# A change to a kernel

A Trainium2 kernel in Tile for eight cores. Each change is traced through the code before it is run; then its result is given, and at the end why.

## The inputs

From the reference program:

~~~python
D_MODEL = 1024
BATCH = 1
SEQ = 128
DEPTH = 2
DEC_BATCH = 1
DEC_SEQ = 1024
PAST_LEN = 128
GRID_W = 64
N_HEADS = 8
N_KV_HEADS = 2
HEAD_DIM = 64
ATTN_WIDTH = N_HEADS * HEAD_DIM
KV_WIDTH = N_KV_HEADS * HEAD_DIM
POOL_WIDTH = D_MODEL - ATTN_WIDTH
POOL_WINDOWS = (2, 4, 8, 16)
N_POOL_GROUPS = len(POOL_WINDOWS)
POOL_GROUP = POOL_WIDTH // N_POOL_GROUPS
FOURIER_WIDTH = D_MODEL // 4
N_FOURIER_GROUPS = 4
FOURIER_GROUP = FOURIER_WIDTH // N_FOURIER_GROUPS
CONV_WIDTH = D_MODEL - FOURIER_WIDTH
CONV_K = 3
D_FF = 2816
FFN_CONV_K = 3
ROPE_THETA = 10000.0
Q_BLOCK = 128
LN_EPS = 1e-6
RMS_EPS = 1e-6
N_EVEN = (DEPTH + 1) // 2
N_ODD = DEPTH // 2
N_ATTN_LAYERS = N_EVEN
IN_EVEN = ATTN_WIDTH + 2 * KV_WIDTH + POOL_WIDTH
IN_ODD = 3 * CONV_WIDTH + FOURIER_WIDTH
DEEPNORM_ALPHA = (2 * DEPTH) ** 0.25
DEEPNORM_BETA = (8 * DEPTH) ** -0.25
kernel_name = 'hybrid_diffusion_prefix_trunk_step'
_drawn_inputs = setup_float32
def setup_float32(seed: int = 0) -> dict:
    key = jax.random.key(0)
    ks = iter(jax.random.split(key, 32))
    def nrm(shape, scale):
        return jax.random.normal(next(ks), shape, jnp.float32) * scale
    D = D_MODEL
    return {
        'x_prompt': nrm((BATCH, SEQ, D), 1.0),
        'x_sample': nrm((DEC_BATCH, DEC_SEQ, D), 1.0),
        'cache_k': nrm((DEC_BATCH, N_ATTN_LAYERS, PAST_LEN, N_KV_HEADS, HEAD_DIM), 1.0),
        'cache_v': nrm((DEC_BATCH, N_ATTN_LAYERS, PAST_LEN, N_KV_HEADS, HEAD_DIM), 1.0),
        'c': nrm((DEC_BATCH, D), 1.0),
        'c_ctx': nrm((D,), 1.0),
        'w_ada': nrm((DEPTH, D, 6 * D), D ** -0.5),
        'b_ada': nrm((DEPTH, 6 * D), 0.02),
        'w_in_even': nrm((N_EVEN, D, IN_EVEN), D ** -0.5),
        'q_norm_g': 1.0 + nrm((N_EVEN, HEAD_DIM), 0.02),
        'k_norm_g': 1.0 + nrm((N_EVEN, HEAD_DIM), 0.02),
        'w_pool': nrm((N_EVEN, N_POOL_GROUPS, POOL_GROUP, POOL_GROUP), POOL_GROUP ** -0.5),
        'pool_scale': 1.0 + nrm((N_EVEN, POOL_WIDTH), 0.02),
        'w_in_odd': nrm((N_ODD, D, IN_ODD), D ** -0.5),
        'conv_w': nrm((N_ODD, CONV_K, CONV_WIDTH), CONV_K ** -0.5),
        'conv_b': nrm((N_ODD, CONV_WIDTH), 0.02),
        'w_out': nrm((DEPTH, D, D), D ** -0.5 * DEEPNORM_BETA),
        'w_up': nrm((DEPTH, D, 2 * D_FF), D ** -0.5),
        'ffn_conv_w': nrm((DEPTH, FFN_CONV_K, D_FF), FFN_CONV_K ** -0.5),
        'ffn_conv_b': nrm((DEPTH, D_FF), 0.02),
        'w_down': nrm((DEPTH, D_FF, D), D_FF ** -0.5 * DEEPNORM_BETA),
        'ln_g': 1.0 + nrm((DEPTH, 2, D), 0.02),
        'ln_b': nrm((DEPTH, 2, D), 0.02),
    }
def setup_float32(seed=0):
    import zlib
    import numpy as np
    out = dict(_drawn_inputs(seed))
    spreads = {}
    factors = {'cache_k': 8.0,
     'cache_v': 8.0,
     'q_norm_g': 8.0,
     'pool_scale': 25.532,
     'conv_b': 8.0,
     'ffn_conv_b': 8.0}
    for name, (base, spread) in spreads.items():
        noise = np.random.default_rng([zlib.crc32(name.encode()), seed]).standard_normal(out[name].shape)
        drawn = base * np.exp(spread * noise) if base else spread * noise
        out[name] = __import__('jax').numpy.asarray(drawn.astype(out[name].dtype))
    for name, factor in factors.items():
        out[name] = (out[name] * factor).astype(out[name].dtype)
    return out
def setup_inputs():
    return {k: jnp.asarray(v).astype(jnp.bfloat16) for k, v in setup_float32(0).items()}
~~~

## The kernel

This version passes the check below. Parts that the changes do not touch are left out, as marked.

~~~python
import math
from contextlib import ExitStack
import ml_dtypes
import numpy as np
from concourse import bass, mybir
from concourse.libnrt import (
    PhysicalAddress,
    get_dma_mask_from_physical,
    logical_to_physical_core_id,
)
from concourse.kernels.custom_comms.operand import DstId, remote_transfer
BF = mybir.dt.bfloat16
# ... lines 13 to 15 left out
AX = mybir.AxisListType
ds = bass.ds
NP_BF = ml_dtypes.bfloat16
ALL = [list(range(8))]
ALPHA = 4.0 ** 0.25
NT = 144
# ... lines 22 to 29 left out
def _consts():
    ident = np.eye(128)
# ... lines 32 to 96 left out
def kernel(tc, ins, outs):
    nc = tc.nc
    y_prompt, y_sample, out_k, out_v = outs
    pid = nc.partition_id()
    par = pid % 2
# ... lines 102 to 106 left out
    with es:
        P = es.enter_context(tc.sbuf_pool(name="persist", bufs=1))
        W = es.enter_context(tc.sbuf_pool(name="weights", bufs=1))
        T = es.enter_context(tc.sbuf_pool(name="temps", bufs=2))
# ... lines 111 to 113 left out
        def mm(tag=None):
            if tag is None:
                bank[0] = (bank[0] + 1) % 8
                tag = "mb" if split_banks[0] and bank[0] in (1, 4, 7) else "mm"
            return PS.tile([128, 512], F32, name=tag, tag=tag, bufs=5 if tag == "mm" else 3)
# ... lines 119 to 124 left out
        def warm(n, dep):
            w = mm()
            in_order([dep] + [nc.tensor.matmul(w[:], ident, ck[:, 0:512], start=True, stop=True) for _ in range(n)])
        loads = []
        def load(out, in_, eng=None, pace=True):
            i = (eng or nc.sync).dma_start(out=out, in_=in_)
            if pace:
                if len(loads) >= 3:
                    tc.add_manual_dep(
                        i.ins, loads[-3].ins.name,
                        mybir.DependencyInfo(mybir.DependencyClass.Sync, mybir.DependencyReason.DATA),
                        reason="pace weight loads",
                    )
                loads.append(i)
            return i
        V, A, G, E = nc.vector, nc.scalar, nc.gpsimd, nc.tensor
# ... lines 141 to 146 left out
        ident, perm = ck[:, 0:128], ck[:, 128:256]
# ... lines 148 to 155 left out
        win0 = W.tile([128, 8, 1280], BF, name="win0", tag="B")
# ... lines 157 to 180 left out
        cTv = cT[:].rearrange("p (c k) -> p k c", c=2)
        ada = P.tile([128, 96, 2], F32, name="ada")
        def ada_mine(nm, w, nblk):
            p = mm()
            pv = p[:, 0:2 * nblk].rearrange("p (b c) -> p b c", c=2)
            for j in range(nblk):
                for k in range(8):
                    E.matmul(pv[:, j, :], w[:, k, j * 128:j * 128 + 128], cTv[:, k, :], start=(k == 0), stop=(k == 7))
            mine = P.tile([128, 2 * nblk], F32, name=f"ada_m{nm}")
            return mine, V.tensor_copy(mine[:], p[:, 0:2 * nblk])
        def gather(ev, mine):
            with tc.collective(replica_groups=ALL, shared_outs=[ev[:]], sems=1) as c:
                (rs,) = c.sems
                inc = c.remote_dma_broadcast_einops(ev[:], mine[:], remote_sem=rs, repeat="R p f -> S p R f")
                c.wait_inc(rs, inc, acquire=[ev[:]])
# ... lines 196 to 198 left out
        def after(i, dep):
            tc.add_manual_dep(
                i.ins, dep.ins.name,
                mybir.DependencyInfo(mybir.DependencyClass.Sync, mybir.DependencyReason.DATA), reason="behind the exchange")
            return i
# ... lines 204 to 208 left out
        bn_t = tab[:, 256:1408].rearrange("p (t g n) -> p t g n", t=2, g=4)
# ... lines 210 to 221 left out
        def load_out(l, tag, dep=None):
# ... lines 223 to 225 left out
            if dep is not None:
                after(i, dep)
            if l == 0:
                for half in range(2):
                    load(w[half * 64:half * 64 + 64, 0:4, :], d[half * 256:half * 256 + 256, :].rearrange("(j p) c -> p j c", p=64))
            else:
# ... lines 232 to 238 stand in the diff
                pr = [None, None]
# ... lines 240 to 254 stand in the diff
        front = ExitStack()
        front.enter_context(tc.manual_schedule(engines={mybir.EngineType.PE, mybir.EngineType.DVE}))
        xh1 = P.tile([128, 1024], BF, name="xh1", tag="xh1")
        xh2 = P.tile([48, 1024], BF, name="xh2", tag="mT")
        prm = P.tile([128, 3, 128], F32, name="prm")
# ... lines 260 to 298 left out
        b_ada_t = P.tile([128, 96], F32, name="b_ada_t")
        V.tensor_copy(b_ada_t[:], pt[:, 0:96])
        ln_apply(xh2, x2, 48, 1)
        u0 = P.tile([128, 8, 176], BF, name="u0", tag="u")
# ... lines 303 to 319 left out
        def mod_v(k):
            V.tensor_scalar(u0[:, k, 0:128], pa[:, k, :], mod(0, 1, k, 0), mod(0, 0, k, 0), op0=ALU.mult, op1=ALU.add)
        for k in (0, 1, 3, 4, 6):
            A.activation(u0[:, k, 0:128], pa[:, k, :], ACT.Identity, scale=mod(0, 1, k, 0), bias=mod(0, 0, k, 0))
        small_mod(0, 32, 1)
        for k in (2, 5, 7):
            mod_v(k)
        pt = param_rows(0, 128)
        V.tensor_copy(prm[:, 0, 96:128], pt[:, 96:128])
        pscale = prm[:, 0, 96:100]
        convw = prm[:, 0, 100:118]
        convb = prm[:, 0, 118:124]
        kg = prm[:, 0, 125:126]
# ... lines 333 to 341 stand in the diff
                n = self.n
                sq = T.tile([128, 288], BF, name="rsq", tag="rsq")
                A.activation(sq[:, 0:n], p[:, 0:n], ACT.Square)
                ms = mm()
                E.matmul(ms[:, 0:n], blkones, sq[:, 0:n], start=True, stop=True)
# ... lines 347 to 353 stand in the diff
                kn = T.tile([128, 288], BF, name="rkn", tag="rkn")
                V.scalar_tensor_tensor(kn[:, 0:n], self.p[:, 0:n], self.g, rst[:, 0:n], op0=ALU.mult, op1=ALU.mult)
                self.kn = kn
                return kn
            def rope(self):
                nb = self.nb
                knv = self.kn[:, 0:nb * NT].rearrange("p (b n) -> p b n", n=NT)[:, :, 0:128]
                pr = mm()
                prv = pr[:, 0:nb * 128].rearrange("p (b n) -> p b n", n=128)
                E.matmul(prv, perm, knv, start=True, stop=True)
                t1 = T.tile([128, 2, 128], BF, name="rt1", tag="rt1")
                t2 = T.tile([128, 2, 128], BF, name="rt2", tag="rt2", bufs=1)
                cb = cos_t.unsqueeze(1).broadcast_to([128, nb, 128])
                sb = sin_t.unsqueeze(1).broadcast_to([128, nb, 128])
# ... lines 368 to 380 stand in the diff
            for k in range(8):
                c0 = 768 + g * 128
                E.matmul(pp[:, 0:176], win0[:, k, c0:c0 + 128], u0[:, k, :], start=(k == 0), stop=(k == 7))
            return pp
        qg = [P.tile([128, 4, 128], BF, name=f"qg{g}") for g in range(2)]
# ... lines 386 to 389 left out
        def q_finish(b2, rq, t1, t2):
            for hh in range(2):
                sl = slice(hh * 64, hh * 64 + 64)
                qv = qg[b2][0:64].rearrange("p (b e) n -> p b e n", e=2)[:, :, hh, :]
                i = V.tensor_tensor(qv[:, :, 0:128], t1[sl, :, :], t2[sl, :, :], op=ALU.add)
                qpv = qp[b2][0:64].rearrange("p (b e n) -> p b e n", e=2, n=16)[:, :, hh, :]
                V.tensor_copy(qpv, rq.kn[sl, 0:288].rearrange("p (b n) -> p b n", n=NT)[:, :, 128:144])
            return i
        pk = mm()
        for k in (0, 1, 2, 3, 4, 5, 6, 7):
            E.matmul(pk[:, 0:NT], win0[:, k, 512:640], u0[:, k, 0:NT], start=(k == 0), stop=(k == 7))
# ... lines 401 to 420 stand in the diff
        rq0.norm()
# ... lines 422 to 428 stand in the diff
        r1_ = rq1.rope()
        q_finish(1, rq1, *r1_)
        pp3 = pool_proj(3)
        A.activation(pT[:, 2, :], pp2[:, 0:176], ACT.Copy)
        A.activation(pT[:, 3, :], pp3[:, 0:176], ACT.Copy)
        after(load(wada2[:, :, 0:256], ins["w_ada"][0, :, ds(pid * 512 + 2048, 256)].rearrange("(k p) c -> p k c", p=128)), kv_i)
        load(wada2[:, :, 256:512], ins["w_ada"][0, :, ds(pid * 512 + 2304, 256)].rearrange("(k p) c -> p k c", p=128))
        for kh in range(3):
# ... lines 437 to 446 left out
        vaug = P.tile([128, 10, 2, 128], BF, name="vaug", tag="e2")
        G.memset(vaug[:, :, 0, 64:128], 1.0)
        G.memset(vaug[:, :, 1, 0:64], 1.0)
        ctxk = P.tile([128, 2, 128], BF, name="ctxk")
# ... lines 451 to 456 left out
        kp = P.tile([128, 2, 128], BF, name="kp")
        vpT = P.tile([128, 128], BF, name="vpT")
# ... lines 459 to 464 left out
        def s_ctx(g):
            pcx = mm("mb")
            for j in range(4):
                E.matmul(pcx[:, j * 128:j * 128 + 128], qg[g][0:128, j, 0:128], ctxk[0:128, g, :], start=True, stop=True)
# ... lines 469 to 475 stand in the diff
            E.matmul(pp[0:64, 0:128], qp[g][0:128, :], kp[0:128, g, :], start=True, stop=True)
            V.tensor_reduce(mxp[:, g:g + 1], pp[0:64, 0:128], axis=AX.X, op=ALU.max)
        def max_cols(g):
            gs = slice(g * 4, g * 4 + 4)
            V.tensor_reduce(mxs[:, gs], mx3[:, gs, :], axis=AX.X, op=ALU.max)
            V.tensor_scalar(mng[:, gs], mxs[:, gs], -1.0, None, op0=ALU.mult)
# ... lines 482 to 488 left out
        def max_row_prompt(g):
            V.tensor_scalar(mnp[:, g:g + 1], mxp[:, g:g + 1], -1.0, None, op0=ALU.mult)
            pm2 = mm()
            E.matmul(pm2[0:1, 0:64], mnp[:, g:g + 1], ident[0:64, 0:64], start=True, stop=True)
            V.tensor_copy(qp[g][64:65, :], pm2[0:1, 0:64])
# ... lines 494 to 499 stand in the diff
        def pool_out(g):
            po = mm()
            E.matmul(po[:, 0:NT], za[:, g, :], bn_t[:, 0, g, :], start=True, stop=False)
            E.matmul(po[:, 0:NT], zb[:, g, :], bn_t[0:48, 1, g, :], start=False, stop=True)
            A.activation(mT[:, 4 + g, :], po[:, 0:NT], ACT.Copy, scale=pscale[:, g:g + 1])
        pza = mm()
        for g in range(4):
            E.matmul(pza[:, g * 128:g * 128 + 128], pT[:, g, 0:128], wpool[:, g, :], start=True, stop=True)
# ... lines 508 to 532 stand in the diff
        E.transpose(pc[:, 128:256], vpT[:], ident)
        A.activation(okv[:].rearrange("p a n -> p (a n)"), pc[:, 0:256], ACT.Copy)
        for g in range(2):
# ... lines 536 to 542 stand in the diff
            return pt
        def pv_tile(po, g, kt, pt):
            E.matmul(po[:], vaug[:, kt, g, :], pt[:], start=(kt == 0), stop=(kt == 8))
        def normalise(g, po):
            o0, s0 = (0, 64) if g == 0 else (64, 0)
            rc = T.tile([128, 512], F32, name="rc", tag="rc", bufs=1)
            for h in range(2):
                hs = slice(h * 256, h * 256 + 256)
                A.activation(rc[o0:o0 + 64, hs], po[s0:s0 + 64, hs], ACT.Ln)
                A.activation(rc[o0:o0 + 64, hs], rc[o0:o0 + 64, hs], ACT.Exp, scale=-1.0)
                V.tensor_tensor(
                    mT[o0:o0 + 64, h * 2:h * 2 + 2, 0:128], po[o0:o0 + 64, hs].rearrange("p (j n) -> p j n", j=2),
                    rc[o0:o0 + 64, hs].rearrange("p (j n) -> p j n", j=2), op=ALU.mult)
        def prompt_attention(g):
# ... lines 557 to 561 left out
            po = mm()
            E.matmul(po[:, 0:64], vaug[:, 9, g, :], pt[:], start=True, stop=True)
            rc = T.tile([128, 64], F32, name="rc2", tag="rc2", bufs=1)
# ... lines 565 to 569 left out
        po = mm()
        last = None
        for kt in range(4):
            pt = st_tile(0, kt)
            s_chunk(1, *chunks.pop(0))
# ... lines 575 to 598 stand in the diff
        G.tensor_copy(ident_f[:], ident)
        lg = prm[:, 2, 0:32].rearrange("p (i k) -> p i k", k=8)
        lb = prm[:, 2, 32:64].rearrange("p (i k) -> p i k", k=8)
# ... lines 602 to 609 left out
            G.tensor_scalar(lnc[:, :, :, j], kcs[:, src], f / 1024, None, op0=ALU.mult)
        for j in (0, 4):
            G.memset(lnc[:, :, :, j], 1 / 1024)
        for kt in range(4, 9):
            pt = st_tile(0, kt)
            if chunks:
                s_chunk(1, *chunks.pop(0))
            pv_tile(po, 0, kt - 1, last)
            last = pt
            if kt == 5:
                max_cols(1)
            if kt == 6:
# ... lines 622 to 630 stand in the diff
            pt = st_tile(1, kt)
# ... lines 632 to 650 stand in the diff
        G.tensor_tensor(lnk[:, 5, :], ksum[:, 3, :], ksum[:, 3, :], op=ALU.mult)
        G.tensor_tensor(lnk[:, 5, :], ksum[:, 4, :], lnk[:, 5, :], op=ALU.subtract)
        G.tensor_scalar(lnk[:, 5, :], lnk[:, 5, :], 0.0, 1e-6, op0=ALU.max, op1=ALU.add)
        lna = P.tile([128, 2, 4, 8], F32, name="lna")
        G.tensor_scalar(lna[:], prm[:, 2, 0:64].rearrange("p (a i k) -> p a i k", a=2, k=8), ALPHA, None, op0=ALU.mult)
# ... lines 656 to 662 stand in the diff
            G.tensor_tensor(Fc[:, li, :, :, 1], scv, lb[:, li, :].unsqueeze(2).broadcast_to([128, 8, 2]), op=ALU.mult)
# ... lines 664 to 674 stand in the diff
        coefr = P.tile([96, 144], BF, name="coefr")
        front.close()
# ... lines 677 to 680 left out
        def send(c, sem, plan):
            for arm in tc.SwitchCoreId([mybir.EngineType.Pool], n=128):
# ... lines 683 to 685 left out
                for d, s, t, n, ph in sorted(items, key=lambda it: bin(get_dma_mask_from_physical(arm.pa.phys, it[4])).count("1")):
# ... lines 687 to 689 left out
                    tr.append(remote_transfer(dst_ids=[DstId(rid=pa.rid, pnc=pa.pnc)], dma_engine_mask=m, remote_sem=sem.sem, src=s, dst=t))
                c.remote_dma_fused(tr)
        split_banks[0] = True
        last_stat = [None]
# ... lines 694 to 709 left out
        vv = lambda: T.tile([128, 2], F32, name="lnv", tag="lnv", bufs=24)
        def rstd(v, bias, power, out=None):
            l_ = vv()
            nc.scalar.activation(l_[:], v, ACT.Ln, bias=bias)
            r_ = vv() if out is None else out
            nc.scalar.activation(r_[:], l_[:], ACT.Exp, scale=power)
            return r_
# ... lines 717 to 726 stand in the diff
            stt, tt = nc.vector.scalar_tensor_tensor, nc.vector.tensor_tensor
            v1 = vv()
            stt(v1[:], m, -1.0, m, op0=ALU.mult, op1=ALU.mult)
            tt(v1[:], v1[:], S1, op=ALU.add)
# ... lines 731 to 749 left out
            R = vv()
# ... lines 751 to 780 left out
        def residual(li, y, r1, mr1, alx):
# ... lines 782 to 786 left out
            for h in range(2):
                hs = slice(h * 4, h * 4 + 4)
# ... lines 789 to 798 left out
        def out_proj(l, mT, alx, li):
# ... lines 800 to 812 left out
            for m in range(8):
                if m not in ps:
                    ps[m] = mm()
                    part(m, 0, n1)
# ... lines 817 to 822 stand in the diff
            nc.vector.tensor_copy(eg[:, :, 1:2], uo[:, :, ds(par * 15 + 128, 1)])
            upeer = P.tile([128, 8, NT], BF, name=f"upeer{l}", tag="upeer")
# ... lines 825 to 830 left out
            with tc.collective(replica_groups=ALL, shared_outs=[upeer[:], ueL[:], ueR[:]], sems=1, alternate_barrier_sems=True) as c:
                (rs,) = c.sems
                send(c, rs, plan)
                c.wait_inc(rs, 16, acquire=[upeer[:], ueL[:], ueR[:]])
# ... lines 835 to 838 left out
            def gmm(p, b, s):
                ci, off = b // 4, (b % 4) * 128
# ... lines 841 to 845 left out
                gmm(early[b], b, 0)
            nc.vector.tensor_copy(U[:, :, 1, 1:129], upeer[:, :, 0:128])
# ... lines 848 to 853 stand in the diff
                e1 = T.tile([128, 8, 4], BF, name="e1", tag="e1")
                nc.vector.tensor_scalar(e1[:, :, 0:2], ueL[:], mL[:, 6 + s:7 + s], None, op0=ALU.mult)
                nc.vector.scalar_tensor_tensor(U[:, :, s, 0:131:130], oth[:, :, 127:144:16], last, e1[:, :, 0:2], op0=ALU.mult, op1=ALU.add)
                nc.vector.tensor_scalar(e1[:, :, 2:4], ueR[:], mL[:, 8 + s:9 + s], None, op0=ALU.mult)
                nc.vector.scalar_tensor_tensor(U[:, :, s, 129:148:18], oth[:, :, 0:129:128], first, e1[:, :, 2:4], op0=ALU.mult, op1=ALU.add)
            h = P.tile([128, 11, 2, NT], BF, name="h", tag="e1")
            for b in range(11):
                ci, off = b // 4, (b % 4) * 128
# ... lines 862 to 875 left out
                nc.vector.scalar_tensor_tensor(t0[:, 1:295], pa[:, 2:296], wv(2), t0[:, 1:295], op0=ALU.mult, op1=ALU.add)
                sl = T.tile([128, 2, 148], BF, name="fsl", tag="fsl")
                nc.scalar.activation(sl[:].rearrange("p s n -> p (s n)")[:, 1:295], t0[:, 1:295], ACT.Silu)
                pgv = pg[:, 0:288].rearrange("p (s n) -> p s n", s=2)
                nc.vector.tensor_tensor(h[:, b, :, 0:128], sl[:, :, 1:129], pgv[:, :, 0:128], op=ALU.mult)
# ... lines 881 to 887 stand in the diff
            ps = P.tile([128, 8, NT], BF, name=f"psend{l}", tag="mT")
            pr_ = P.tile([128, 8, NT], BF, name=f"precv{l}", tag="upeer")
# ... lines 890 to 896 left out
            with tc.collective(replica_groups=ALL, shared_outs=[pr_[:]], sems=1, alternate_barrier_sems=True) as c:
                (rs,) = c.sems
                send(c, rs, lambda r: [(r ^ 1, ps[:], pr_[:], 16)])
                c.wait_inc(rs, 16, acquire=[pr_[:]])
            if l == 1:
                return finish(h, pr_, alx)
            y, sq, ygs = act_tile("y", "y"), act_tile("sq", "lsq"), act_tile("ygs", "ygs")
            st = stats_begin()
# ... lines 905 to 911 stand in the diff
                down(held[m], m, 0, False)
                for q in cl:
                    close(q)
            return y, ygs, st
        y, ygs, st = out_proj(0, mT, alx, 0)
# ... lines 917 to 926 left out
        def late_loads(dep):
            for wt, o, c0, n in W1:
                for q0 in range(0, n, 256):
                    i = load(wt[:, :, o + q0:o + q0 + 256], win1_d[:, :, c0 + q0:c0 + q0 + 256])
                    if dep is not None:
                        after(i, dep)
                        dep = None
            load(tabb[:], tb_d[ds(pid, 1)].rearrange("o p (k c) -> p (o k) c", k=8))
            load_out(1, "out")
        tabb = W.tile([128, 8, 256], BF, name="tabb", tag="wada1")
        y, ygs, st = ffn(0, u, alx, y, r1, mr1, lambda y, ygs: pair_scale(1, y, ygs))
# ... lines 938 to 945 stand in the diff
        mine2 = P.tile([128, 312], BF, name="f_mine")
        pf = mm()
# ... lines 948 to 952 left out
        nc.scalar.activation(mine2[:, 0:288], pf[:, 0:288], ACT.Copy)
        for i in range(6):
            ph, pc = mm(), mm()
            for k in range(8):
# ... lines 957 to 963 stand in the diff
        e2 = mine2[:, 288:312].rearrange("p (i e) -> p i e", e=4)
        nc.vector.tensor_copy(e2[:, :, 0:2], hcx[:, :, 1:132:130])
        nc.vector.tensor_copy(e2[:, :, 2:4], hcx[:, :, 128:147:18])
        ev2 = P.tile([128, 8, 312], BF, name="f_all", tag="e2")
        with tc.collective(replica_groups=ALL, shared_outs=[ev2[:]], sems=1) as c:
            (rs_,) = c.sems
            inc = c.remote_dma_broadcast_einops(ev2[:], mine2[:], remote_sem=rs_, repeat="R p f -> S p R f")
            c.wait_inc(rs_, inc, acquire=[ev2[:]])
# ... lines 972 to 978 left out
        for i in range(6):
# ... lines 980 to 982 left out
            nc.scalar.activation(bg[:, i, :], pb[:, 0:NT], ACT.Copy)
        edL = ev2[:, ds((pid + 7) % 8, 1), 288:312].rearrange("p o (i e) -> p (o i) e", e=4)
# ... lines 985 to 991 stand in the diff
            V.tensor_tensor(dst, dst, ee[:, e], op=ALU.add)
        mT = P.tile([128, 8, NT], BF, name="mT1", tag="mT")
        for i in range(0, 6, 3):
            V.tensor_tensor(mT[:, i:i + 3, 0:128], cv[:, i:i + 3, 1:129], bg[:, i:i + 3, 0:128], op=ALU.mult)
            V.tensor_tensor(mT[:, i:i + 3, 128:144], cv[:, i:i + 3, 131:147], bg[:, i:i + 3, 128:144], op=ALU.mult)
# ... lines 997 to 1007 left out
        for b in range(2):
            At = T.tile([128, 288], BF, name="fA", tag="fA")
            nc.scalar.activation(At[:], pAs[b][:, 0:288], ACT.Copy)
            po = mm()
# ... lines 1012 to 1023 left out
        ya = [ob[h][:, 0:8, :] for h in range(2)]
        yp = [ob[0][:, 8 + h, :] for h in range(2)]
# ... lines 1026 to 1030 left out
        def finish(h, pr_, alx):
            y, sq, yg = act_tile("y", "y"), act_tile("sq", "lsq"), act_tile("ygs", "ygs")
            with tc.collective(replica_groups=ALL, shared_outs=[ya[0], ya[1], yp[0], yp[1]], sems=3, alternate_barrier_sems=True) as c:
                for q, (t0, t1) in enumerate(GROUPS):
# ... lines 1035 to 1037 left out
                    po = [mm(), mm()]
                    prev = [None]
                    held = {}
# ... lines 1041 to 1044 left out
                    def close(m):
# ... lines 1046 to 1051 left out
                        chain(E.matmul(stp[0:n, 0:1], y[:, m, t0:t1], lnc[:, 3, m, 0:1], start=(m == 0), stop=False))
                        chain(E.matmul(stp[0:n, 4:5], sq[:, m, t0:t1], lnc[:, 3, m, 0:1], start=False, stop=(m == 7)))
                        i = E.matmul(po[m // 4][0:n, (m % 4) * 128:(m % 4) * 128 + 128], yg[:, m, t0:t1], ident, start=(m % 4 == 0), stop=False)
                        chain(i)
                    def down(m):
# ... lines 1057 to 1063 stand in the diff
                            close(m - lag)
                    for m in range(8 - lag, 8):
                        close(m)
                    st = T.tile([128, 5], F32, name="sst1", tag="sst")
# ... lines 1068 to 1074 left out
                    A.activation(cf[0:n, 1:2], l_[0:n, 0:1], ACT.Exp, scale=0.5)
                    A.activation(r_[0:n, 0:1], l_[0:n, 0:1], ACT.Exp, scale=-0.5)
                    pc = mm()
                    E.matmul(pc[0:2, 0:n], cf[0:n, :], ident[0:n, 0:n], start=True, stop=True)
                    cfr = T.tile([2, 128], BF, name="cfr", tag="cfr")
# ... lines 1080 to 1086 stand in the diff
                    plans = [[(0, 0), (0, 1)]] if q == 0 else [[(1, 0)], [(1, 1)]]
                    for items in plans:
                        sem = c.sems[0 if q == 0 else 1 + items[0][1]]
                        for arm in tc.SwitchCoreId([mybir.EngineType.Pool], n=128):
# ... lines 1091 to 1096 left out
                            for q_, hf in items:
# ... lines 1098 to 1100 left out
                                for src, dst, ne in parts:
                                    e = pick(mask, ne)
                                    mask &= ~e
                                    tr.append(remote_transfer(dst_ids=to, dma_engine_mask=e, remote_sem=sem.sem, src=src, dst=dst))
                            c.remote_dma_fused(tr)
                            if r == 0:
                                acq = [t for q_, hf in items for t in ([ya[hf][64 * q_:64 * q_ + 64]] + ([yp[hf]] if q_ else []))]
                                c.wait_inc(sem, 64, acquire=acq)
# ... lines 1109 to 1117 stand in the diff
~~~

## The check

Each version is built for the chip and then run in the instruction-level simulator with its race detector on. The run must end, and the outputs must be finite and agree with the reference within bounds. A version can fail by a data race, a semaphore race, a deadlock, NaN or inf, wrong values, a read of memory that it has not written, or a refusal by the build. The simulator fills memory that was never written with NaN and refuses most reads of bytes that still belong to an earlier tile. Tile gives a tile its slot at its first write; tiles of one tag take their slots in the order in which the code first writes them, while other ready work may be reordered; a deadlock over slots is found when the kernel is built.

## Change 1, to the kernel above

~~~diff
--- before.py
+++ after.py
@@ -232,7 +232,7 @@
                 load(w[:, 0:4, :], d[0:512, :].rearrange("(k p) c -> p k c", p=128))
             wout[l] = w
         CH = ((0, 512), (512, 512), (1024, 384))
-        def load_up(l):
+        def load_up(l, dep=None):
             d = ins["w_up"][l].rearrange("(k p) c -> p k c", p=128)
             ws = []
             for ci, (c0, n) in enumerate(CH):
@@ -240,15 +240,21 @@
                 for s in (1, 0):
                     w = W.tile([128, 8, n], BF, name=f"wup{l}_{ci}_{s}", tag=f"up{ci}{s}")
                     for kh in range(2):
-                        load(w[:, kh * 4:kh * 4 + 4, :], d[:, kh * 4:kh * 4 + 4, ds(par * 1408 + (s * 2816 + c0), n)])
+                        i = load(w[:, kh * 4:kh * 4 + 4, :], d[:, kh * 4:kh * 4 + 4, ds(par * 1408 + (s * 2816 + c0), n)])
+                        if dep is not None:
+                            after(i, dep)
+                            dep = None
                     pr[s] = w
                 ws.append(pr)
             wup[l] = ws
-        def load_dn(l, tag):
+        def load_dn(l, tag, dep=None):
             w = W.tile([128, 11, 1024], BF, name=f"wdn{l}", tag=tag)
             d = ins["w_down"][l].rearrange("(k p) c -> p k c", p=128)
             for k0, k1 in ((0, 2), (2, 4), (4, 6), (6, 8), (8, 10), (10, 11)):
-                load(w[:, k0:k1, :], d[:, k0:k1, :])
+                i = load(w[:, k0:k1, :], d[:, k0:k1, :])
+                if dep is not None:
+                    after(i, dep)
+                    dep = None
             wdn[l] = w
         wada2 = W.tile([128, 8, 1280], BF, name="wada2", tag="A")
         win1_d = ins["w_in_odd"][0].rearrange("(k p) c -> p k c", p=128)
@@ -333,9 +339,14 @@
         qg8 = P.tile([128, 1], F32, name="qg8")
         V.tensor_scalar(qg8[:], prm[:, 0, 124:125], 0.125, None, op0=ALU.mult)
         small_mod(32, 48, 0)
-        mine = P.tile([128, 432], BF, name="kv_mine")
-        G.memset(mine[64:128, 0:288], 0.0)
-        G.memset(mine[64:65, 0:288], 1.0)
+        KP = 80
+        minek = P.tile([KP, 288], BF, name="k_mine")
+        minev = P.tile([128, 144], BF, name="v_mine")
+        evk = P.tile([128, 8, 288], BF, name="k_all", tag="e1")
+        evv = P.tile([128, 8, 144], BF, name="v_all", tag="evv")
+        G.memset(minek[64:KP, :], 0.0)
+        G.memset(minek[64:65, :], 1.0)
+        G.memset(evk[64:128], 0.0)
         class Rms:
             def __init__(self, p, nb, g):
                 self.p, self.nb, self.n, self.g = p, nb, nb * NT, g
@@ -347,7 +358,7 @@
                 self.ms = ms
             def norm(self):
                 n = self.n
-                lnv = T.tile([128, 288], F32, name="rln", tag="rln", bufs=1)
+                lnv = T.tile([128, 288], F32, name="rln", tag="rc", bufs=1)
                 A.activation(lnv[:, 0:n], self.ms[:, 0:n], ACT.Ln, bias=eps[:])
                 rst = T.tile([128, 288], F32, name="rst", tag="rst", bufs=1)
                 A.activation(rst[:, 0:n], lnv[:, 0:n], ACT.Exp, scale=-0.5)
@@ -368,13 +379,10 @@
                 V.tensor_tensor(t1[:, 0:nb, :], knv, cb, op=ALU.mult)
                 V.tensor_tensor(t2[:, 0:nb, :], prv, sb, op=ALU.mult)
                 return t1, t2
-        def q_proj(b2):
-            pq = mm()
-            for b in range(2):
-                for k in range(8):
-                    c0 = (b2 * 2 + b) * 128
-                    E.matmul(pq[:, b * NT:b * NT + NT], win0[:, k, c0:c0 + 128], u0[:, k, 0:NT], start=(k == 0), stop=(k == 7))
-            return pq
+        def q_half(pq, b2, b):
+            for k in range(8):
+                c0 = (b2 * 2 + b) * 128
+                E.matmul(pq[:, b * NT:b * NT + NT], win0[:, k, c0:c0 + 128], u0[:, k, 0:NT], start=(k == 0), stop=(k == 7))
         pT = P.tile([128, 4, 176], BF, name="pT", tag="pT")
         def pool_proj(g):
             pp = mm("mb")
@@ -401,20 +409,28 @@
         pv = mm()
         for k in range(8):
             E.matmul(pv[:, 0:128], u0[:, k, 0:128], win0[:, k, 640:768], start=(k == 0), stop=(k == 7))
+        rk = Rms(pk, 1, kg)
         for k in range(8):
             E.matmul(pv[:, 128:144], win0[:, k, 640:768], u0[:, k, 128:144], start=(k == 0), stop=(k == 7))
-        rk = Rms(pk, 1, kg)
-        V.tensor_copy(mine[:, 288:432], pv[:, 0:144])
-        pq0 = q_proj(0)
         kn = rk.norm()
+        V.tensor_copy(minev[:], pv[:, 0:144])
+        pq0 = mm()
+        q_half(pq0, 0, 0)
         t1, t2 = rk.rope()
+        q_half(pq0, 0, 1)
         for g in range(2):
             sl = slice(g * 64, g * 64 + 64)
-            V.tensor_tensor(mine[0:64, g * 144:g * 144 + 128], t1[sl, 0, :], t2[sl, 0, :], op=ALU.add)
-            V.tensor_copy(mine[0:64, g * 144 + 128:g * 144 + 144], kn[sl, 128:144])
-        ev = P.tile([128, 8, 432], BF, name="kv_all", tag="e1")
-        gather(ev, mine)
-        pq1 = q_proj(1)
+            V.tensor_tensor(minek[0:64, g * 144:g * 144 + 128], t1[sl, 0, :], t2[sl, 0, :], op=ALU.add)
+            kv_i = V.tensor_copy(minek[0:64, g * 144 + 128:g * 144 + 144], kn[sl, 128:144])
+        with tc.collective(replica_groups=ALL, shared_outs=[evk[0:KP], evv[:]], sems=2) as c:
+            ka, va = c.sems
+            ik = c.remote_dma_broadcast_einops(evk[0:KP], minek[:], remote_sem=ka, repeat="R p f -> S p R f")
+            iv = c.remote_dma_broadcast_einops(evv[:], minev[:], remote_sem=va, repeat="R p f -> S p R f")
+            c.wait_inc(ka, ik, acquire=[evk[0:KP]])
+            c.wait_inc(va, iv, acquire=[evv[:]])
+        pq1 = mm()
+        q_half(pq1, 1, 0)
+        q_half(pq1, 1, 1)
         rq0 = Rms(pq0, 2, qg8[:])
         pp0 = pool_proj(0)
         rq1 = Rms(pq1, 2, qg8[:])
@@ -422,7 +438,7 @@
         pp1 = pool_proj(1)
         r0 = rq0.rope()
         rq1.norm()
-        kv_i = q_finish(0, rq0, *r0)
+        q_finish(0, rq0, *r0)
         A.activation(pT[:, 0, :], pp0[:, 0:176], ACT.Copy)
         A.activation(pT[:, 1, :], pp1[:, 0:176], ACT.Copy)
         pp2 = pool_proj(2)
@@ -469,7 +485,7 @@
             V.tensor_reduce(mx3[:, g * 4:g * 4 + 4, 2], pcx[:].rearrange("p (j n) -> p j n", j=4), axis=AX.X, op=ALU.max)
         def s_chunk(g, j, hf):
             s_ = mm("mb")
-            E.matmul(s_[:], qg[g][0:128, j, 0:128], ev[0:128, hf * 4:hf * 4 + 4, g * 144:g * 144 + 128], start=True, stop=True)
+            E.matmul(s_[:], qg[g][0:128, j, 0:128], evk[:, hf * 4:hf * 4 + 4, g * 144:g * 144 + 128], start=True, stop=True)
             V.tensor_reduce(mx3[:, g * 4 + j, hf:hf + 1], s_[:], axis=AX.X, op=ALU.max)
         def s_prompt(g):
             pp = mm()
@@ -494,6 +510,24 @@
         mT = P.tile([128, 8, NT], BF, name="mT0", tag="mT")
         za = P.tile([128, 4, 128], BF, name="za", tag="za")
         zb = P.tile([48, 4, 128], BF, name="zb", tag="xh1")
+        am2 = P.tile([128, 8], F32, name="ada_m2")
+        def ada_mm(nblk, off):
+            p = mm()
+            pv_ = p[:, 0:2 * nblk].rearrange("p (b c) -> p b c", c=2)
+            for j in range(nblk):
+                for k in range(8):
+                    E.matmul(pv_[:, j, :], wada2[:, k, off + j * 128:off + j * 128 + 128], cTv[:, k, :], start=(k == 0), stop=(k == 7))
+            return p
+        def ada2a():
+            return ada_mm(4, 0)
+        def evac_z():
+            A.activation(za[:], pza[:].rearrange("p (g n) -> p g n", g=4), ACT.Copy)
+            A.activation(zb[:], pzb[0:48, :].rearrange("p (g n) -> p g n", g=4), ACT.Copy)
+        def pool_out(g):
+            po = mm()
+            E.matmul(po[:, 0:NT], za[:, g, :], bn_t[:, 0, g, :], start=True, stop=False)
+            E.matmul(po[:, 0:NT], zb[:, g, :], bn_t[0:48, 1, g, :], start=False, stop=True)
+            A.activation(mT[:, 4 + g, :], po[:, 0:NT], ACT.Copy, scale=pscale[:, g:g + 1])
         def evac_z():
             A.activation(za[:], pza[:].rearrange("p (g n) -> p g n", g=4), ACT.Copy)
             A.activation(zb[:], pzb[0:48, :].rearrange("p (g n) -> p g n", g=4), ACT.Copy)
@@ -508,25 +542,27 @@
         pzb = mm()
         for g in range(4):
             E.matmul(pzb[0:48, g * 128:g * 128 + 128], pT[:, g, 128:176], wpool[:, g, :], start=True, stop=True)
+        chunks = [(j, hf) for j in range(4) for hf in range(2)]
+        s_ctx(0)
+        s_chunk(0, *chunks[0])
+        s_chunk(0, *chunks[1])
         evac_z()
-        s_ctx(0)
+        for i in range(2, 8):
+            s_chunk(0, *chunks[i])
+            if i >= 5:
+                pool_out(i - 5)
+        max_cols(0)
         s_ctx(1)
-        chunks = [(j, hf) for j in range(4) for hf in range(2)]
-        for i, (j, hf) in enumerate(chunks):
-            s_chunk(0, j, hf)
-            if i in (2, 3, 4, 5):
-                pool_out(i - 2)
-        max_cols(0)
         s_chunk(1, *chunks[0])
+        pam2 = ada2a()
         pm = max_rows(0)
-        s_chunk(1, *chunks[1])
         put_rows(0, pm)
-        chunks = chunks[2:]
+        chunks = chunks[1:]
         for g in range(2):
-            G.tensor_copy(vaug[:, 0:8, g, g * 64:g * 64 + 64], ev[:, :, 288 + g * 64:288 + g * 64 + 64])
+            G.tensor_copy(vaug[:, 0:8, g, g * 64:g * 64 + 64], evv[:, :, g * 64:g * 64 + 64])
         for g in range(2):
-            G.tensor_copy(kp[:, g, :].rearrange("p (r n) -> p r n", n=16), ev[:, :, g * 144 + 128:g * 144 + 144])
-        G.tensor_copy(vpT[:].rearrange("p (r n) -> p r n", n=16), ev[:, :, 416:432])
+            G.tensor_copy(kp[:, g, :].rearrange("p (r n) -> p r n", n=16), evk[:, :, g * 144 + 128:g * 144 + 144])
+        G.tensor_copy(vpT[:].rearrange("p (r n) -> p r n", n=16), evv[:, :, 128:144])
         pc = PS.tile([128, 512], BF, name="pc", tag="mm")
         for g in range(2):
             E.transpose(pc[:, g * 64:g * 64 + 64], kp[0:64, g, :], ident[0:64, 0:64])
@@ -536,7 +572,7 @@
             G.tensor_copy(vaug[:, 9, g, g * 64:g * 64 + 64], okv[:, 1, g * 64:g * 64 + 64])
         def st_tile(g, kt):
             st = mm()
-            lh = ev[:, kt, g * 144:g * 144 + 128] if kt < 8 else ctxk[:, g, :]
+            lh = evk[:, kt, g * 144:g * 144 + 128] if kt < 8 else ctxk[:, g, :]
             E.matmul(st[:], lh, qg[g][:, :, 0:128], start=True, stop=True)
             pt = T.tile([128, 512], BF, name="pexp", tag="pexp", bufs=3)
             A.activation(pt[:], st[:], ACT.Exp)
@@ -575,24 +611,18 @@
             if last is not None:
                 pv_tile(po, 0, kt - 1, last)
             last = pt
-        am2, am2_i = ada_mine("2", wada2, 10)
-        g2v = P.tile([128, 8, 20], F32, name="ada_g2")
+        V.tensor_copy(am2[:], pam2[:, 0:8])
+        g2v = P.tile([128, 8, 8], F32, name="ada_g2")
         gather(g2v, am2)
+        pool_out(3)
         pt = param_rows(2, 128)
         V.tensor_copy(prm[:, 2, :], pt[:, 0:128])
         pt = param_rows(1, 88)
         V.tensor_copy(prm[:, 1, 0:88], pt[:, 0:88])
-        g2r = g2v[:].rearrange("p r (b c) -> p r b c", c=2)
         G.tensor_tensor(
-            ada[:, 16:48, :].rearrange("p (r b) c -> p r b c", r=8), g2r[:, :, 0:4, :],
-            b_ada_t[:, 16:48].rearrange("p (r b) -> p r b", r=8).unsqueeze(3).broadcast_to([128, 8, 4, 2]), op=ALU.add)
-        G.tensor_tensor(
-            ada[:, 48:96, :].rearrange("p (r b) c -> p r b c", r=8), g2r[:, :, 4:10, :],
-            b_ada_t[:, 48:96].rearrange("p (r b) -> p r b", r=8).unsqueeze(3).broadcast_to([128, 8, 6, 2]), op=ALU.add)
-        for o in (32, 56, 80):
-            G.tensor_scalar(ada[:, o:o + 8, :], ada[:, o:o + 8, :], 1.0, None, op0=ALU.add)
-        convw = prm[:, 2, 100:118]
-        convb = prm[:, 2, 118:124]
+            ada[:, 16:48, :], g2v[:].rearrange("p r (b c) -> p (r b) c", c=2),
+            b_ada_t[:, 16:48].unsqueeze(2).broadcast_to([128, 32, 2]), op=ALU.add)
+        G.tensor_scalar(ada[:, 32:40, :], ada[:, 32:40, :], 1.0, None, op0=ALU.add)
         mL = P.tile([128, 10], F32, name="mL")
         G.tensor_copy(mL[:], tab[:, 1440:1450])
         ident_f = P.tile([128, 128], F32, name="ident_f")
@@ -622,9 +652,7 @@
                 pm = max_rows(1)
                 put_rows(1, pm)
         pv_tile(po, 0, 8, last)
-        for g in range(2):
-            s_prompt(g)
-            max_row_prompt(g)
+        rc0 = T.tile([128, 512], F32, name="rc0", tag="rc", bufs=1)
         po1 = mm()
         last = None
         for kt in range(9):
@@ -632,19 +660,28 @@
             if last is not None:
                 pv_tile(po1, 1, kt - 1, last)
             last = pt
-            if kt == 1:
-                normalise(0, po)
+            if kt == 0:
+                s_prompt(0)
+                s_prompt(1)
+                V.reciprocal(rc0[0:64, 0:256], po[64:128, 0:256])
             if kt == 2:
+                max_row_prompt(0)
+                max_row_prompt(1)
+                V.reciprocal(rc0[0:64, 256:512], po[64:128, 256:512])
+                V.tensor_tensor(
+                    mT[0:64, 0:4, 0:128], po[0:64, :].rearrange("p (j n) -> p j n", j=4),
+                    rc0[0:64, :].rearrange("p (j n) -> p j n", j=4), op=ALU.mult)
+            if kt == 3:
                 pk = mm()
                 E.matmul(pk[:, 0:160], ones_d, kcs[:].rearrange("p j i k -> p (j i k)"), start=True, stop=True)
-            if kt == 3:
+                ksum = P.tile([128, 5, 4], F32, name="ksum")
+                V.tensor_reduce(ksum[:], pk[:, 0:160].rearrange("p (j i k) -> p j i k", j=5, i=4), axis=AX.X, op=ALU.add)
+            if kt == 5:
                 prompt_attention(0)
-            if kt == 5:
+            if kt == 6:
                 prompt_attention(1)
         pv_tile(po1, 1, 8, last)
         normalise(1, po1)
-        ksum = P.tile([128, 5, 4], F32, name="ksum")
-        V.tensor_reduce(ksum[:], pk[:, 0:160].rearrange("p (j i k) -> p j i k", j=5, i=4), axis=AX.X, op=ALU.add)
         lnk = P.tile([128, 6, 4], F32, name="lnk")
         for j, src, f in ((0, 0, -1.0), (1, 1, 1.0), (2, 2, -2.0), (3, 3, -2.0), (4, 3, 1.0)):
             G.tensor_scalar(lnk[:, j, :], ksum[:, src, :], f, None, op0=ALU.mult)
@@ -656,7 +693,8 @@
         Fc = P.tile([128, 3, 8, 2, 4], F32, name="Fc")
         FR = P.tile([96, 8, 128], BF, name="FR")
         Fb = P.tile([128, 3, 8, 8], BF, name="Fb")
-        for li, (l, sc_, sh_) in enumerate(((0, 4, 3), (1, 1, 0), (1, 4, 3))):
+        def fields(li):
+            l, sc_, sh_ = ((0, 4, 3), (1, 1, 0), (1, 4, 3))[li]
             scv = ada[:, l * 48 + sc_ * 8:l * 48 + sc_ * 8 + 8, :]
             shv = ada[:, l * 48 + sh_ * 8:l * 48 + sh_ * 8 + 8, :]
             G.tensor_tensor(Fc[:, li, :, :, 0], scv, lg[:, li, :].unsqueeze(2).broadcast_to([128, 8, 2]), op=ALU.mult)
@@ -664,11 +702,13 @@
             G.tensor_copy(Fc[:, li, :, :, 2], scv)
             G.tensor_copy(Fc[:, li, :, :, 3], shv)
             G.tensor_copy(Fb[:, li].rearrange("p k c -> p (k c)"), Fc[:, li].rearrange("p k c j -> p (k c j)"))
+        fields(0)
         def field_rows(li):
             pt = PS.tile([128, 8, 128], BF, name="ptf", tag="mm")
             for k in range(8):
                 E.transpose(pt[0:8, k, :], Fb[:, li, k, :], ident)
             V.tensor_copy(FR[32 * li:32 * li + 8], pt[0:8])
+        field_rows(0)
         coef = P.tile([128, 24], BF, name="coef")
         G.memset(coef[:], 0.0)
         G.memset(coef[:].rearrange("p (s q) -> p s q", q=12)[:, :, 3], 1.0)
@@ -717,10 +757,25 @@
         def bcast(p, v):
             nc.tensor.matmul(p[:, 0:128], v[:, 0:1].broadcast_to([128, 128]), ident_f[:], start=True, stop=True)
             nc.tensor.matmul(p[:, 128:144], v[:, 1:2].broadcast_to([128, 128]), ident_f[:, 112:128], start=True, stop=True)
+        am3 = P.tile([128, 12], F32, name="ada_m3")
+        g3v = P.tile([128, 8, 12], F32, name="ada_g3")
+        def gap(li):
+            if li == 0:
+                p = ada_mm(6, 512)
+                V.tensor_copy(am3[:], p[:, 0:12])
+        def ada3():
+            gather(g3v, am3)
+            G.tensor_tensor(
+                ada[:, 48:96, :], g3v[:].rearrange("p r (b c) -> p (r b) c", c=2),
+                b_ada_t[:, 48:96].unsqueeze(2).broadcast_to([128, 48, 2]), op=ALU.add)
+            for o in (56, 80):
+                G.tensor_scalar(ada[:, o:o + 8, :], ada[:, o:o + 8, :], 1.0, None, op0=ALU.add)
+            fields(1)
+            fields(2)
         def pair_ln(li, st_ps, ygs, uo):
             kc = lambda j: lnk[:, j, li:li + 1]
-            field_rows(li)
-            warm(6, last_stat[0])
+            gap(li)
+            warm(8 if li else 4, last_stat[0])
             st = T.tile([128, 2, 6], F32, name="sst", tag="sst")
             nc.vector.tensor_copy(st[:], st_ps)
             m, S4, S2, S5, S1, S3 = (st[:, :, c] for c in range(6))
@@ -817,6 +872,8 @@
                 part(m, n1, 8)
                 evac(ps[m], m, y, sq, ygs, st, li, l, 2, alx, sc)
             return y, ygs, st
+        got_u = [None]
+        got_p = [None]
         def ffn(l, uo, alx, y1, r1, mr1, finish):
             eg = T.tile([128, 8, 2], BF, name="eg", tag="eg")
             nc.vector.tensor_copy(eg[:, :, 0:1], uo[:, :, ds(par * 127, 1)])
@@ -848,6 +905,7 @@
             got = nc.vector.tensor_copy(U[:, :, 1, 131:147], upeer[:, :, 128:144])
             if l == 0:
                 late_loads(got)
+            got_u[0] = got
             for s, own, oth in ((0, uo, upeer), (1, upeer, uo)):
                 first = mL[:, 4 + s:5 + s]
                 last = mL[:, 5 - s:6 - s]
@@ -881,7 +939,11 @@
                 nc.vector.tensor_tensor(h[:, b, :, 128:144], sl[:, :, 131:147], pgv[:, :, 128:144], op=ALU.mult)
                 if b == 3:
                     residual(2 * l, y1, r1, mr1, alx)
+                if b == 1 and l == 0:
+                    ada3()
                 if b == 6 and l == 0:
+                    field_rows(1)
+                    field_rows(2)
                     A.dma_start(out=out_k[0, 0].rearrange("t g d -> t (g d)"), in_=okv[:, 0, :])
                     A.dma_start(out=out_v[0, 0].rearrange("t g d -> t (g d)"), in_=okv[:, 1, :])
             nc.scalar.preload_act_table_set("natural_log_exp_and_others")
@@ -905,7 +967,9 @@
             sc = finish(y, ygs)
             held = {}
             def close(m):
-                nc.tensor.matmul(held[m][:, 0:NT], ident, pr_[:, m, :], start=False, stop=True)
+                i = nc.tensor.matmul(held[m][:, 0:NT], ident, pr_[:, m, :], start=False, stop=True)
+                if got_p[0] is None:
+                    got_p[0] = i
                 evac(held.pop(m), m, y, sq, ygs, st, 2 * l + 1, l, 5, alx, sc)
             for m, cl in ((0, ()), (1, ()), (2, (0,)), (3, (1, 2)), (4, (3,)), (5, (4, 5)), (6, (6,)), (7, (7,))):
                 held[m] = mm()
@@ -938,8 +1002,7 @@
         u = P.tile([128, 8, NT], BF, name="u", tag="u")
         r1, mr1 = pair_ln(1, st, ygs, u)
         alx = P.tile([128, 8, NT], BF, name="alx", tag="alx")
-        load_up(1)
-        load_dn(1, "dn")
+        load_up(1, got_p[0])
         hcx = P.tile([128, 6, 148], BF, name="hcx", tag="pT")
         V.memset(hcx[:, :, 0:131:130], 0.0)
         V.memset(hcx[:, :, 129:148:18], 0.0)
@@ -957,7 +1020,7 @@
                 nc.tensor.matmul(ph[:, 0:NT], w1k(i * 128, k), u[:, k, :], start=(k == 0), stop=(k == 7))
             for k in range(8):
                 nc.tensor.matmul(pc[:, 0:NT], w1k(1536 + i * 128, k), u[:, k, :], start=(k == 0), stop=(k == 7))
-            hs = T.tile([128, NT], F32, name="hs", tag="hs")
+            hs = T.tile([128, NT], F32, name="hs", tag="rsq")
             nc.scalar.activation(hs[:], ph[:, 0:NT], ACT.Copy)
             nc.vector.tensor_tensor(hcx[:, i, 1:129], pc[:, 0:128], hs[:, 0:128], op=ALU.mult)
             nc.vector.tensor_tensor(hcx[:, i, 131:147], pc[:, 128:144], hs[:, 128:144], op=ALU.mult)
@@ -985,7 +1048,8 @@
         edR = ev2[:, ds((pid + 1) % 8, 1), 288:312].rearrange("p o (i e) -> p (o i) e", e=4)
         fpT = P.tile([128, 2, 128], BF, name="fpT")
         for b in range(2):
-            V.tensor_copy(fpT[:, b, :].rearrange("p (r n) -> p r n", n=16), ev2[:, :, 256 + b * 16:272 + b * 16])
+            got_f = V.tensor_copy(fpT[:, b, :].rearrange("p (r n) -> p r n", n=16), ev2[:, :, 256 + b * 16:272 + b * 16])
+        load_dn(1, "dn", got_f)
         ee = P.tile([128, 2, 6, 2], F32, name="ee")
         for e, (ed, c0, mk, cj, dst) in enumerate(((edL, 2, 2, 0, cv[:, :, 1:132:130]), (edR, 0, 3, 2, cv[:, :, 128:147:18]))):
             V.scalar_tensor_tensor(ee[:, e], ed[:, :, c0:c0 + 2], mL[:, mk:mk + 1], convw[:, cj * 6:cj * 6 + 6].unsqueeze(2).broadcast_to([128, 6, 2]), op0=ALU.mult, op1=ALU.mult)
@@ -1057,7 +1121,7 @@
                         held[m] = mm()
                         for k in range(11):
                             E.matmul(held[m][:, 0:n], wdn[1][:, k, m * 128:m * 128 + 128], h[:, k, 0, t0:t1], start=(k == 0), stop=False)
-                    lag = 2 if q == 0 else 1
+                    lag = 4 if q == 0 else 1
                     for m in range(8):
                         down(m)
                         if m >= lag:
@@ -1080,7 +1144,7 @@
                     V.tensor_copy(cfr[:, 0:n], pc[0:2, 0:n])
                     for hf in range(2):
                         E.matmul(po[hf][0:n, :], cfr[:, 0:n], gb_rows[:, hf * 512:hf * 512 + 512], start=False, stop=True)
-                        if hf == 0 or q == 0:
+                        if hf == 0:
                             A.activation(xo[q][hf], po[hf][0:n, :], ACT.Copy, scale=r_[0:n, 0:1])
                         else:
                             V.tensor_scalar(xo[q][hf], po[hf][0:n, :], r_[0:n, 0:1], None, op0=ALU.mult)
@@ -1109,9 +1173,10 @@
             return None
         ffn(1, u, alx, y, r1, mr1, finish)
         ysv = y_sample[0].rearrange("(r q p) c -> q p r c", q=2, p=64)
-        for q in range(2):
-            for hf in range(2):
-                hs = slice(hf * 512, hf * 512 + 512)
-                (nc.sync if hf == 0 else nc.scalar).dma_start(out=ysv[q][:, :, hs], in_=ya[hf][64 * q:64 * q + 64])
-                if q == 1:
-                    (nc.sync if hf == 0 else nc.scalar).dma_start(out=y_prompt[0][:, hs], in_=yp[hf])
+        with tc.If(pid == 0):
+            for q in range(2):
+                for hf in range(2):
+                    hs = slice(hf * 512, hf * 512 + 512)
+                    nc.sync.dma_start(out=ysv[q][:, :, hs], in_=ya[hf][64 * q:64 * q + 64])
+                    if q == 1:
+                        nc.sync.dma_start(out=y_prompt[0][:, hs], in_=yp[hf])
~~~

### Trace

1. Hunks, in order.
- `load_up`/`load_dn` gain `dep`.
- `mine`/`ev` split into `minek` [80,288], `minev` [128,144], `evk` (tag e1), `evv` (tag evv); two memsets on `minek`, one on `evk[64:128]`.
- `rln` moves to tag rc.
- `q_proj` becomes `q_half`; the K/V exchange becomes one collective with `sems=2`; `kv_i` is now a copy into `minek`.
- `s_chunk`, `st_tile` read `evk`; `vaug`, `vpT` read `evv`.
- `am2`, `ada_mm`, `ada2a` added; `evac_z` and `pool_out` defined again.
- Group 0 score order changed; `chunks = chunks[1:]` replaces `chunks[2:]`.
- `am2` copied after the first loop; `g2v` [128,8,8]; the later `convw`/`convb` rebinding removed.
- `rc0` by `V.reciprocal`; prompt work and `ksum` moved inside the loop.
- `fields(li)`, `gap`, `ada3`, `field_rows` moved.
- `got_u`, `got_p`, `got_f`; `hs` to tag rsq; `lag = 4`; evacuation choice changed; output DMAs under `tc.If(pid == 0)` on sync.

2. Exchange. Does every row that `evk[:, kt, ...]` feeds to PE have a writer? `G.memset(evk[64:128], 0.0)` covers 64..127 and the broadcast writes 0..79. `minek` rows 0..63 are written for g=0 and g=1 by the add (128 columns) and `kn` copy (16 columns), 2 x 144 = 288. Rows 64..79 hold 0 with row 64 set to 1. `minev` receives all 144 columns. Partitions 64..79 of `evk` have two writers, the memset and remote data; `shared_outs=[evk[0:KP], evv[:]]` names them in the collective after the memset. Each transfer has its own semaphore, `ka` and `va`, so neither wait can be filled by the other's increment. Nothing fails here.

3. Consumers. `evv[:, :, g*64 : g*64+64]` and `evv[:, :, 128:144]` match the old 288.. and 416:432 offsets less 288. `kp` reads `evk` columns g*144+128 to g*144+144, within 288. Shapes hold.

4. Tag rc, bufs=1. `rln` (1152 B) fits under `rc` (2048 B). First-write order is three `rln`, `rc0`, then `rc` of `normalise(1, po1)`. Each `rln` is last read by the Exp in `norm`; `rc0` is last read in the kt == 2 multiply. `rc0[0:64]` has columns 0:256 and 256:512 both written before that multiply. `V.reciprocal` takes one PSUM input, and the multiply takes one PSUM and one SBUF input, which the Trainium skill's PSUM page permits: at most one PSUM tensor input per VectorE instruction. Closed.

5. Group 0 scores. `chunks` has 8 entries: (0,0),(0,1),(1,0),(1,1),(2,0),(2,1),(3,0),(3,1). `s_ctx(0)` writes column 2 of `mx3` for heads 0..3. `s_chunk(0, ...)` runs for indices 0, 1, then 2..7. `max_cols(0)` follows all eight, so `mx3[:, 0:4, :]` is complete. `pool_out(i - 5)` gives 0, 1, 2; `pool_out(3)` follows later. Closed.

6. Group 1 scores. Are all eight chunks reduced before `max_cols(1)`? `s_ctx(1)` writes column 2 for heads 4..7. `s_chunk(1, *chunks[0])` writes `mx3[:, 4, 0]`. The old second call, `s_chunk(1, *chunks[1])`, is deleted, and `chunks = chunks[1:]` leaves seven.
 First loop, `for kt in range(4)`, pops unconditionally:
- kt=0 (0,1)
- kt=1 (1,0)
- kt=2 (1,1)
- kt=3 (2,0)

 Three are left: (2,1), (3,0), (3,1).
 Second loop, `for kt in range(4, 9)`, `if chunks:` pops:
- kt=4 (2,1)
- kt=5 (3,0), then `if kt == 5: max_cols(1)`
- kt=6 (3,1)

 At kt=5 `mx3[:, 7, 1]` has no writer yet. The old count was six left, the last popped at kt=5, just before `max_cols(1)`. No printed line changes the 5.

7. What does that read do? `max_cols(1)` runs `V.tensor_reduce(mxs[:, gs], mx3[:, gs, :], axis=AX.X, op=ALU.max)` with gs = 4:8, so it reads column 1 of head 7. `front.enter_context(tc.manual_schedule(engines={... PE, ... DVE}))` fixes DVE to code order, so the kt=6 reduce cannot move ahead. Tile orders the late write behind the read; it does not supply a value. The printed writers of `mx3` are `s_ctx` and `s_chunk`; its allocation is in an omitted line, so a prefill there cannot be excluded. With the printed lines, those bytes hold NaN. `mxs[:, 7]` and `mng[:, 7]` are made from that read, then `max_rows(1)`/`put_rows(1, pm)` feed head 3 of `qg[1]`, whose scores enter `ACT.Exp` in `st_tile(1, kt)`. A merely low finite maximum could cancel in normalisation; a NaN maximum would not.

8. `pam2` lifetime. It holds an mm slot from `ada2a()` until after the first loop. Beside it live `pm` or `pc`, `po` and one or two `st`: five at most. Its reader `V.tensor_copy(am2[:], pam2[:, 0:8])` waits only for PE work already ahead. No cycle is seen.

9. `ada` split. Blocks 16..47 come from `g2v` (8 ranks x 4) and 48..95 from `g3v` (8 x 6). `am3` is written in `gap(0)` before `ada3()` at b == 1 gathers it. `fields(1)`, `fields(2)` follow the add, and `field_rows(1)`, `field_rows(2)` come at b == 6. `fields(0)` uses l=0, sc 4 and sh 3: rows 24..39, inside 16..47. The +1 for 32..39 is kept, and 56 and 80 are in `ada3`. Good.

10. `convw`. The rebinding to `prm[:, 2, 100:118]` is gone, leaving `prm[:, 0, 100:118]`, copied from columns 96:128 of group 0. Whether both rows hold the same weights is in omitted lines, so this stays unresolved.

11. `lag = 4`. Up to five `held` tiles join `po[0]` and a statistics tile, seven of eight banks; the mm/mb split depends on a rotation count over omitted lines. Possible trouble, not established.

12. Rest. `got_p[0]` is set in `close` before `load_up(1, got_p[0])`; `got_f` is bound before `load_dn`. `hs` (576 B) equals `rsq` (576 B). The final DMAs read tiles acquired under `if r == 0`, now restricted to pid 0. These close.

13. Weighing. Step 6 is met on every schedule: a column is read one trip before its writer. Steps 10 and 11 are open and weaker. The forecast is that the unwritten maximum appears as NaN at `max_cols(1)` and spreads through group 1's attention; the underlying cause is a read before the write, so the neighbouring label G remains possible.

Verdict before the run: it produces NaN or inf (chance of passing: 10 in 100).

### Result

The version read memory that it had not written, or went out of bounds.

~~~text
concourse.bass_interp.WorkerFailure: Worker process crashed during simulation: 1 (exit code 1), 2 (exit code 1), 3 (exit code 1), 4 (exit code 1), 5 (exit code 1), 6 (exit code 1), 7 (exit code 1), 8 (exit code 1)
Worker 1 raised RuntimeError: Attempt to read data for sbuf tensor mx3_519 (id: 77) accessed memory that's partially uninitialized
(The other workers' errors are in this exception's `raised`, and on stderr.)
~~~

## Trying a fix

Step 6 found this fault: worker 1's `mx3_519` is the `mx3` that `max_cols(1)` reads at kt == 5, before chunk (3,1) writes `mx3[:, 7, 1]` at kt == 6. A repair must place the reduction after that chunk; moving it one trip keeps the shortened prologue.

~~~diff
--- before.py
+++ after.py
@@ -647,5 +647,5 @@
             pv_tile(po, 0, kt - 1, last)
             last = pt
-            if kt == 5:
+            if kt == 6:
                 max_cols(1)
             if kt == 6:
~~~

At kt == 6 the last chunk is popped before `max_cols(1)`, and `max_rows(1)` follows, so all three columns of heads 4 to 7 are written first and no PSUM tile is added. The build already accepted the slot order, including `lag = 4`. The main remaining risk is values that the crash hid, chiefly `convw` now taken from group 0 of `prm`; the later exchanges and the output under `pid == 0` are smaller ones. Chance of passing: 79 in 100.

The patched version gave wrong values.

~~~text
AssertionError: relative error 4.194385e-01 > 2e-2
assert 0.4194385046070533 < 0.02
~~~

### A second try, on top of the first

The first fault is gone: no unwritten `mx3` is reported, and the run reaches the comparison. The message gives a relative error of 4.194385e-01 against 2e-2, but names no output. Step 10 had left the likeliest source open. The change deletes `convw = prm[:, 2, 100:118]` and `convb = prm[:, 2, 118:124]`, so layer 1's convolution uses the early bindings to group 0 of `prm`. In the passing kernel the rebinding came before the printed use in `ee`, so group 0's values were not the ones proved there. Both column ranges are written, so a wrong choice gives finite wrong values, not NaN. That group 0 holds other numbers rests on omitted lines and is only likely. A repair has to supply group 2's columns; rebinding after `param_rows(2, 128)` does so and keeps the split of `ada`.

~~~diff
--- before.py
+++ after.py
@@ -624,4 +624,6 @@
             b_ada_t[:, 16:48].unsqueeze(2).broadcast_to([128, 32, 2]), op=ALU.add)
         G.tensor_scalar(ada[:, 32:40, :], ada[:, 32:40, :], 1.0, None, op0=ALU.add)
+        convw = prm[:, 2, 100:118]
+        convb = prm[:, 2, 118:124]
         mL = P.tile([128, 10], F32, name="mL")
         G.tensor_copy(mL[:], tab[:, 1440:1450])
~~~

The two names again select the columns with which the kernel passed, and `prm[:, 2, :]` is still copied whole before them. The patch adds no tile, instruction or semaphore, so it brings no new count or space risk. The rest of the conditioning split, the exchange and the attention recount correctly in the printed code. The doubt is whether group 0 really differs; if it does not, the same error returns from another line. Chance of passing: 70 in 100.

The patched version passed the check.

The run confirms that group 2's columns are what layer 1's convolution needs, a point the try had guessed from left-out lines. Together the patches cure both faults in the check; the patched version was not run on a chip. The first try gives up one trip between the `max_cols(1)` reduce and `max_rows(1)`, and the second restores two deleted rebindings. Binding `convw` and `convb` to group 2 at their first definition would also serve, provided that no left-out line in between uses group 0's columns through these names.

## Why change 1 failed

The rule for the first fault, that every byte is written before it is read, comes from the check. Before the change two early chunks and six later ones put the last write at kt=5, just ahead of `max_cols(1)`. `manual_schedule` fixes code order on DVE and moves no late write forward.

The second fault follows another rule: deleting a rebinding of a Python name sends every later use back to the earlier binding. Both ranges of `prm` are written, so no check of written bytes objects; only the comparison with the reference can. The old rebinding to group 2 had protected the convolution. The runs bear this out: with the order of `mx3` mended the values were wrong, and restoring the two rebindings alone made the version pass.

On a chip (not run) the first fault would fold leftover SBUF bytes into head 7's maximum and omit chunk (3,1); a benign leftover could cancel in normalisation, a large one would not.

The trace in hindsight. The first cause was found, in step 6; the outcome named was not the one met.

Step 7's "those bytes hold NaN" and step 13's "appears as NaN" carried the forecast past the first failure: the simulator raised on the read of `mx3` itself, so no NaN reached an output.

Step 10 held the second fault and left it "unresolved", and step 13 ranked it as "weaker". The runs settle it: group 0's columns give wrong values, and group 2's pass.

Step 11's count of seven stands on the printed lines. `po = [mm(), mm()]` names two tiles, but a tile takes its slot at its first write, and `po[m // 4]` first reaches `po[1]` in `close(4)`, after the loop over `down(m)`. Until then at most five `held`, `po[0]` and one `stp` are live; from `close(4)` on, four `held`, two `po` and one `stp`. The patched version keeps `lag = 4`, so this doubt closes at the build.

The first message also settles step 7's doubt about a prefill of `mx3`: there was none over all of it.

To carry over. When a change moves work out of a shared list of chunks that later loops pop, recount the pops trip by trip up to the first line that reads the combined result, and check that the last chunk is written before it. When it deletes a rebinding of a name, show that no later line uses the name or that the earlier binding holds the same values, or expect wrong values that no check of written bytes reports.
